# A change to a kernel

A Trainium2 kernel in Tile. Each change is traced through the code before it is run; then its result is given, and at the end why.

## The inputs

From the reference program:

~~~python
D_MODEL = 1024
BATCH = 1
SEQ = 128
DEPTH = 2
DEC_BATCH = 1
DEC_SEQ = 512
PAST_LEN = 128
GRID_W = 64
N_HEADS_A = 4
HEAD_DIM_A = 64
V_DIM_A = 2 * HEAD_DIM_A
QK_WIDTH = N_HEADS_A * 2 * HEAD_DIM_A
WIDTH_A = N_HEADS_A * V_DIM_A
N_GROUPS_B = 4
CHUNK = 128
GROUP_DIM_B = 128
WIDTH_B = N_GROUPS_B * GROUP_DIM_B
IN_WIDTH_0 = 2 * QK_WIDTH + WIDTH_A + 2 * WIDTH_B
MIX_WIDTH_0 = WIDTH_A + WIDTH_B
WIDTH_C = D_MODEL
CONV_W = 3
D_FF = 4 * D_MODEL
ROPE_BASE = 10000.0
ROPE_PAIRS = HEAD_DIM_A // 4
LN_EPS = 1e-5
Q_BLOCK = 128
ALPHA = (2 * DEPTH) ** 0.25
BETA = (8 * DEPTH) ** -0.25
LAMBDA_INIT_0 = 0.8 - 0.6 * math.exp(-0.3 * 0)
kernel_name = 'hybrid_diffattn_sgu_shortconv_deepnorm_step'
_drawn_inputs = setup_inputs
def setup_inputs(seed: int = 0) -> dict:
    key = jax.random.key(seed)
    ks = iter(jax.random.split(key, 64))
    f = jnp.float32
    d = D_MODEL
    def nrm(shape, scale):
        return jax.random.normal(next(ks), shape, f) * scale
    return {
        'x_prompt': nrm((BATCH, SEQ, d), 1.0),
        'x_sample': nrm((DEC_BATCH, DEC_SEQ, d), 1.0),
        'cache_k0': nrm((DEC_BATCH, PAST_LEN, N_HEADS_A, 2, HEAD_DIM_A), 1.0),
        'cache_v0': nrm((DEC_BATCH, PAST_LEN, N_HEADS_A, V_DIM_A), 1.0),
        'c': nrm((DEC_BATCH, d), 1.0),
        'c_ctx': nrm((d,), 1.0),
        'w_mod0': nrm((d, 6 * d), d ** -0.5),
        'b_mod0': nrm((6 * d,), 0.02),
        'w_in0': nrm((d, IN_WIDTH_0), d ** -0.5),
        'lambda_q1_0': nrm((HEAD_DIM_A,), 0.1),
        'lambda_k1_0': nrm((HEAD_DIM_A,), 0.1),
        'lambda_q2_0': nrm((HEAD_DIM_A,), 0.1),
        'lambda_k2_0': nrm((HEAD_DIM_A,), 0.1),
        'subln_g0': 1.0 + nrm((V_DIM_A,), 0.02),
        'sgu_w0': nrm((N_GROUPS_B, CHUNK, CHUNK), CHUNK ** -0.5),
        'sgu_b0': 1.0 + nrm((N_GROUPS_B, CHUNK), 0.02),
        'w_out0': nrm((MIX_WIDTH_0, d), BETA * MIX_WIDTH_0 ** -0.5),
        'ln_mix_g0': 1.0 + nrm((d,), 0.02),
        'ln_mix_b0': nrm((d,), 0.02),
        'w_ff1_0': nrm((d, D_FF), d ** -0.5),
        'w_ff2_0': nrm((D_FF, d), BETA * D_FF ** -0.5),
        'ln_ff_g0': 1.0 + nrm((d,), 0.02),
        'ln_ff_b0': nrm((d,), 0.02),
        'w_mod1': nrm((d, 6 * d), d ** -0.5),
        'b_mod1': nrm((6 * d,), 0.02),
        'w_in1': nrm((d, 3 * WIDTH_C), d ** -0.5),
        'conv_w1': nrm((CONV_W, WIDTH_C), CONV_W ** -0.5),
        'w_out1': nrm((WIDTH_C, d), BETA * WIDTH_C ** -0.5),
        'ln_mix_g1': 1.0 + nrm((d,), 0.02),
        'ln_mix_b1': nrm((d,), 0.02),
        'w_ff1_1': nrm((d, D_FF), d ** -0.5),
        'w_ff2_1': nrm((D_FF, d), BETA * D_FF ** -0.5),
        'ln_ff_g1': 1.0 + nrm((d,), 0.02),
        'ln_ff_b1': nrm((d,), 0.02),
    }
def setup_inputs(seed=0):
    import zlib
    import numpy as np
    out = dict(_drawn_inputs(seed))
    spreads = {}
    factors = {'cache_k0': 3.418,
     'cache_v0': 3.065,
     'lambda_q1_0': 28.324,
     'lambda_k1_0': 44.278,
     'lambda_q2_0': 3.991,
     'lambda_k2_0': 64.0,
     'subln_g0': 39.679,
     'sgu_b0': 26.508,
     'ln_mix_g1': 2.713,
     'ln_mix_b1': 2.922,
     'ln_ff_g1': 7.706,
     'ln_ff_b1': 7.812}
    for name, (base, spread) in spreads.items():
        noise = np.random.default_rng([zlib.crc32(name.encode()), seed]).standard_normal(out[name].shape)
        drawn = base * np.exp(spread * noise) if base else spread * noise
        out[name] = __import__('jax').numpy.asarray(drawn.astype(out[name].dtype))
    for name, factor in factors.items():
        out[name] = (out[name] * factor).astype(out[name].dtype)
    return out
~~~

## The kernel

This version passes the check below. Parts that the changes do not touch are left out, as marked.

~~~python
from contextlib import ExitStack, nullcontext
import numpy as np
import concourse.bass as bass
import concourse.tile as tile
from concourse import mybir
F32 = mybir.dt.float32
F32R = mybir.dt.float32r
I32 = mybir.dt.int32
AF = mybir.ActivationFunctionType
ALU = mybir.AluOpType
AX = mybir.AxisListType
PSUM = bass.MemoryType.PSUM
P = 128
D = 1024
KT = D // P
NS = 512
NP = 128
T = NS + NP
HALF = 320
NH = 4
DEPTH = 2
ALPHA = (2 * DEPTH) ** 0.25
EPS = 1e-5
LAMBDA_INIT = 0.2
QK_SCALE = 0.125
SEGS = {0: [(0, HALF, 0)], 1: [(HALF, NS, 0), (NS, T, 1)]}
COLS = {0: (0, HALF), 1: (HALF, T)}
FULL = [(0, NS, 0), (NS, T, 1)]
LOOKAHEAD = 3
AHEAD = 36
WARM = (10, 10)
ORDER = ("F a1 C0 V0 b1 a2 X0 F V1 b2 F a3 F F N0 C1 M0 b3 V2 a4 "
         "b4 V3 a5 b5 F F V4 X1 F F F F C2 a6 N1 F M1 V5 b6 X2 "
         "F V6 N2 a7 b7 F F C3 F M2 V7 X3 N3 M3").split()
def build(ctx, tc, io):
    nc = tc.nc
    V, S, G = nc.vector, nc.scalar, nc.gpsimd
    const = ctx.enter_context(tc.tile_pool(name="const", bufs=1))
    hp = ctx.enter_context(tc.tile_pool(name="hp", bufs=16))
    rawp = ctx.enter_context(tc.tile_pool(name="rawp", bufs=4))
    w1p = ctx.enter_context(tc.tile_pool(name="w1p", bufs=4))
    dramp = ctx.enter_context(tc.tile_pool(name="dramp", bufs=1, space=bass.MemoryType.DRAM))
    def split(hl, src):
        S.copy(out=hl[:, 0], in_=src)
        V.tensor_tensor(out=hl[:, 1], in0=src, in1=hl[:, 0].bitcast(F32), op=ALU.subtract)
    PASSES = ((0, 0), (0, 1), (1, 0))
    def mm3(ps, lhs, rhs, first, last):
        for n, (i, j) in enumerate(PASSES):
            nc.tensor.matmul(ps, lhs(i), rhs(j), start=first and n == 0, stop=last and n == 2)
    wpools = [w1p]
    stream = {"loaded": 0, "next": 0, "w": {}, "slot": 0}
    NSTRIP = io["wall"].shape[0]
    def raw_tile():
        return rawp.tile([P, D], F32, name="raw")
    def prepare(i):
        raw = raw_tile()
        nc.sync.dma_start(out=raw, in_=io["wall"][i])
        pool = wpools[stream["slot"] % len(wpools)]
        stream["slot"] += 1
        w = pool.tile([P, 2, D], F32R, name="w")
        split(w, raw)
        stream["w"][i] = w
    def prefetch(i):
        while stream["loaded"] <= min(i, NSTRIP - 1):
            prepare(stream["loaded"])
            stream["loaded"] += 1
    def strip(ahead=True, behind=None):
        i = stream["next"]
        stream["next"] += 1
        if ahead:
            prefetch(i + LOOKAHEAD)
        with nullcontext() if behind is None else tc.issue_after(behind.ins):
            step_background()
        return stream["w"].pop(i)
    def load(name, shape, src=None, pool=const, start=nc.sync.dma_start):
        t = pool.tile(shape, F32, name=name)
        start(out=t, in_=io[name] if src is None else src)
        return t
    start_dma = []
    def in_turn():
        return tc.issue_after(start_dma[-1].ins) if start_dma else nullcontext()
    def start_load(out, in_):
        with in_turn():
            start_dma.append(nc.sync.dma_start(out=out, in_=in_))
    cT = load("cT", [P, KT, 2], start=start_load)
    sel0 = load("sel0", [P, 2], start=start_load)
    bmod = [load("bmod0", [P, 48], start=start_load), None]
    mean_h = const.tile([P, P], F32, name="mean_h")
    G.memset(mean_h, 1.0 / P)
    mean_w = const.tile([P, P], F32, name="mean_w")
    G.memset(mean_w, 1.0 / D)
    eps_t = const.tile([P, 1], F32, name="eps_t")
    G.memset(eps_t, EPS)
    cs = const.tile([P, KT, 32], F32, name="cs")
    G.memset(cs, 0.0)
    silu = S.activation(out=cs[:, :, 0:2], in_=cT, func=AF.Silu)
    with tc.issue_after(silu.ins):
        S.preload_act_table_set("natural_log_exp_and_others")
    modT = [const.tile([P, 2, 6, KT], F32, name=f"modT{i}") for i in range(2)]
    def mod_finish(views):
        for out, in0, in1, scale in views:
            if scale:
                V.scalar_tensor_tensor(out=out, in0=in0, scalar=1.0, in1=in1, op0=ALU.add, op1=ALU.add)
            else:
                V.tensor_tensor(out=out, in0=in0, in1=in1, op=ALU.add)
    def mod_section(layer, sec, ps, rows):
        for k in range(KT):
            raw = raw_tile()
            nc.sync.dma_start(out=raw, in_=io[f"wmod{layer}"][k * P:(k + 1) * P, sec * D:(sec + 1) * D])
            for j in range(4):
                nc.tensor.matmul(ps[32 * j:32 * j + 32, 0:256], cs[:, k, :], raw[:, j * 256:(j + 1) * 256],
                                 start=k == 0, stop=k == KT - 1)
            yield
        msb = rows()
        S.copy(out=msb[:, 0:256], in_=ps[:, 0:256])
        p2 = ps[:, 256:272].rearrange("p (f j i) -> p f j i", f=2, j=4)
        for f in range(2):
            nc.tensor.matmul(p2[:, f], msb[:, f * P:(f + 1) * P], sel.rearrange("p (j i) -> p j i", j=4),
                             start=True, stop=True)
        pv = p2.rearrange("p f j i -> p j f i")
# ... lines 121 to 124 left out
    def mod_products(layer, sec, rows):
        for f in range(KT):
            raw = raw_tile()
            nc.sync.dma_start(out=raw, in_=io["wmodT"][6 * layer + sec - 5, f])
            for i in range(2):
                out = raw if i == 1 else tp.tile([P, D], mybir.dt.bfloat16, name="unused", tag="acc", bufs=1)
                V.scalar_tensor_tensor(out=out, in0=raw, scalar=1.0, in1=rows[:, i], op0=ALU.mult, op1=ALU.mult,
                                       accum_out=modT[layer][:, i, sec, f:f + 1])
            yield
        mod_finish([(modT[layer][:, i, sec, :], modT[layer][:, i, sec, :],
                     bmod[layer][:, sec * KT:(sec + 1) * KT], sec in (1, 4)) for i in range(2)])
    def mod_products_of(sections, rows):
        for layer, sec in sections:
            yield from mod_products(layer, sec, rows)
    def mod_sections(sections, tile_, rows):
        for layer, sec in sections:
            yield from mod_section(layer, sec, tile_(), rows)
    background = []
    def behind(gen, rate):
        background.append([gen, rate])
    def step_background(n=None):
        while background:
            gen, rate = background[0]
            for _ in range(rate if n is None else n):
                if next(gen, "end") == "end":
                    background.pop(0)
                    break
            else:
                return
            if n is None:
                return
    def mod_load(f):
        raws = []
        for a in range(2):
            raws.append(hp.tile([P, 4, 2 * P], F32, name="mraw", tag="h"))
            start_load(raws[a], io["wstart"][f, a])
        return raws
    def mod_products_start(raws, ps):
        for a in range(2):
            for j in range(4):
                nc.tensor.matmul(ps[32 * j:32 * j + 32, 0:2 * P], cs[:, 4 * a + j, :], raws[a][:, j],
                                 start=a == 0, stop=a == 1)
    input_done = []
    def mod_finish_start(f, ps, rows):
        msb = rows()
        with nullcontext() if f == 0 else tc.issue_after(input_done[f - 1][0].ins):
            S.copy(out=msb[:, 0:2 * P], in_=ps[:, 0:2 * P])
        p2 = ps[:, 2 * P:2 * P + 4].rearrange("p (s i) -> p s i", s=2)
        for s in range(2):
            nc.tensor.matmul(p2[:, s, :], msb[:, s * P:(s + 1) * P], sel0, start=True, stop=True)
        mod_finish([(modT[0][:, :, s, f], p2[:, s, :],
                     bmod[0][:, s * KT + f:s * KT + f + 1].broadcast_to([P, 2]), s == 1) for s in range(2)])
    def modulate(hl, x, sc, sh, segs, tmp_pool, c0):
        lo, hi = segs[0][0], segs[-1][1]
        hf = tmp_pool.tile([P, hi - lo], F32, name="hf")
        for a, b, i in segs:
            S.activation(out=hf[:, a - lo:b - lo], in_=x[:, a - c0:b - c0], func=AF.Identity, scale=sc(i), bias=sh(i))
        S.copy(out=hl[:, 0, lo:hi], in_=hf)
        V.tensor_tensor(out=hl[:, 1, lo:hi], in0=hf, in1=hl[:, 0, lo:hi].bitcast(F32), op=ALU.subtract)
    def htile(name):
        return hp.tile([P, 2, T], F32R, name=name, tag="h")
    p1 = ExitStack()
    pa = ExitStack()
    ep = pa.enter_context(tc.tile_pool(name="ep", bufs=4, side="right"))
    atp = pa.enter_context(tc.tile_pool(name="atp", bufs=1, side="right"))
    p1c = p1.enter_context(tc.tile_pool(name="p1c", bufs=1))
    qkp = p1.enter_context(tc.tile_pool(name="qkp", bufs=2))
    rp = p1.enter_context(tc.tile_pool(name="rp", bufs=2))
    sp = p1.enter_context(tc.tile_pool(name="sp", bufs=4))
    p0 = ExitStack()
    mmp = p0.enter_context(tc.tile_pool(name="mm0", bufs=7, space=PSUM))
    msp = p0.enter_context(tc.tile_pool(name="msp", bufs=1, space=PSUM))
    def rows1():
        return rp.tile([P, 512], F32, name="rows", tag="s1")
    hin, xs, ms = [None] * KT, [None] * (KT // 2), [None] * KT
    def start_x(j, half):
        if xs[j] is None:
            xs[j] = hp.tile([P, 2, T], F32, name="x", tag="h")
        k = slice(0, 2) if half is None else slice(half, half + 1)
        start_load(xs[j][:, k], io["xT"][:, 2 * j + k.start:2 * j + k.stop])
    start_raw = []
    def start_strip(half=None):
        if half != 1:
            start_raw.append(raw_tile())
        c = slice(0, D) if half is None else slice(half * 512, half * 512 + 512)
        start_load(start_raw[-1][:, c], io["wall"][len(start_raw) - 1][:, c])
    def start_split(i, half=None, after=()):
        if i not in stream["w"]:
            stream["w"][i] = w1p.tile([P, 2, D], F32R, name="w")
            stream["slot"] += 1
            stream["loaded"] += 1
        w, raw = stream["w"][i], start_raw[i]
        c = slice(0, D) if half is None else slice(half * 512, half * 512 + 512)
        with ExitStack() as order:
            for ins in after:
                order.enter_context(tc.issue_after(ins.ins))
            S.copy(out=w[:, 0, c], in_=raw[:, c])
            V.tensor_tensor(out=w[:, 1, c], in0=raw[:, c], in1=w[:, 0, c].bitcast(F32), op=ALU.subtract)
    def start_mod(k):
        ms[k] = msp.tile([P, 512], F32, name="ms")
        mod_products_start(raws.pop(k), ms[k])
    def start_input(k):
        mod_finish_start(k, ms[k], rows1)
        hin[k] = htile(f"hin{k}")
        x, hf = xs[k // 2][:, k % 2], rp.tile([P, T], F32, name="hf", bufs=3)
        for a, b, i in FULL:
            sc, sh = modT[0][:, i, 1, k:k + 1], modT[0][:, i, 0, k:k + 1]
            act = S.activation(out=hin[k][:, 0, a:b], in_=x[:, a:b], func=AF.Identity, scale=sc, bias=sh)
            V.tensor_scalar(out=hf[:, a:b], in0=x[:, a:b], scalar1=sc, scalar2=sh, op0=ALU.mult, op1=ALU.add)
        low = V.tensor_tensor(out=hin[k][:, 1], in0=hf, in1=hin[k][:, 0].bitcast(F32), op=ALU.subtract)
        input_done.append((act, low))
    start_ps = {}
    def start_products(i, k, halves=(0, 1)):
        wv = stream["w"][k // 2].rearrange("p a (k i c) -> p a k i c", k=2, i=4)
        for half in halves:
            c0, c1 = COLS[half]
            if (i, half) not in start_ps:
                start_ps[i, half] = mmp.tile([P, HALF], F32, name="mm")
            mm3(start_ps[i, half], lambda a: wv[:, a, k % 2, i, :], lambda a: hin[k][:, a, c0:c1], k == 0, k == KT - 1)
    raws = {0: mod_load(0)}
    start_strip(0)
    start_x(0, 0)
    raws[1] = mod_load(1)
    start_strip(1)
    start_x(0, 1)
    with tc.manual_schedule(engines={mybir.EngineType.PE}):
        start_ps[3, 0] = mmp.tile([P, HALF], F32, name="mm")
        def keep_warm(n):
            for _ in range(n):
                nc.tensor.matmul(start_ps[3, 0][:, 0:P], mean_w, mean_w, start=True, stop=True)
        def start_next(k):
            start_mod(k)
            if k + 2 < KT:
                raws[k + 2] = mod_load(k + 2)
            if k % 2 == 0 and k + 2 < KT:
                start_strip()
                start_x(k // 2 + 1, None)
        keep_warm(WARM[0])
        start_next(0)
        start_split(0, 0)
        start_input(0)
        keep_warm(WARM[1])
        start_split(0, 1, input_done[0])
        start_next(1)
        start_products(0, 0)
        start_input(1)
        for k in range(KT):
            if k > 0:
                start_products(0, k)
            start_products(1, k)
            if k > 0 and k + 2 < KT:
                start_next(k + 2)
            start_products(2, k)
            if k == 0:
                start_next(2)
            if k + 2 < KT:
                start_input(k + 2)
            start_products(3, k, (0,))
            if k % 2 == 0 and k + 2 < KT:
                start_split(k // 2 + 1, None, input_done[k + 2])
        for k in range(KT):
            start_products(3, k, (1,))
    late = ExitStack()
    late.enter_context(in_turn())
    silu_rows = dramp.tile([2, D], F32, name="silu_rows")
    for i in range(2):
        nc.sync.dma_start(out=silu_rows[i].rearrange("(k p) -> p k", p=P), in_=cs[:, :, i])
    cosT = load("cosT", [P, NS], pool=p1c)
    sinT = load("sinT", [P, NS], pool=p1c)
    def proj_halves(w):
        wv = w.rearrange("p a (k c) -> p a k c", k=KT)
        for half in range(2):
            c0, c1 = COLS[half]
            ps = mmp.tile([P, HALF], F32, name="mm")
            for k in range(KT):
                mm3(ps, lambda i: wv[:, i, k, :], lambda i: hin[k][:, i, c0:c1], k == 0, k == KT - 1)
            yield half, c0, c1, ps
    shuf = [(j + 16) % 32 for j in range(32)]
    def qk_result(kind, h, f):
        if kind == "k":
            nc.sync.dma_start(out=io["new_k"][:, h], in_=f[:, NS:T])
    def rotary(kind, h, f):
        s1 = rp.tile([P, NS], F32, name="s1")
        V.stream_shuffle(out=s1, in_=f[:, 0:NS], mask=shuf)
        V.tensor_tensor(out=s1, in0=s1, in1=sinT, op=ALU.mult)
        V.tensor_tensor(out=f[:, 0:NS], in0=f[:, 0:NS], in1=cosT, op=ALU.mult)
        V.tensor_tensor(out=f[:, 0:NS], in0=f[:, 0:NS], in1=s1, op=ALU.add)
        if kind == "q":
            t = qkp.tile([P, 2, T], F32R, name="q")
            split(t, f)
        else:
            t = qkp.tile([P, 2, P + T], F32R, name="k")
            ck = rp.tile([P, P], F32, name="ck", bufs=1)
            nc.sync.dma_start(out=ck, in_=io["ckT"][:, h])
            split(t[:, :, 0:P], ck)
            split(t[:, :, P:P + T], f)
        return t
    vt = []
    def token_major(consume, tile_, between=None):
        for block in range(2):
            ws = [strip() for _ in range(2)]
            wv = [w.rearrange("p a (k c) -> p a k c", k=4) for w in ws]
            for t in range(T // P):
                ps = tile_([P, 256])
                for k in range(KT):
                    mm3(ps, lambda i: hin[k][:, i, t * P:(t + 1) * P], lambda i: wv[k // 4][:, i, k % 4, :],
                        k == 0, k == KT - 1)
                consume(t, block, ps)
            if block == 0 and between is not None:
                between()
    def v_consume(t, block, ps):
        cols = slice(256 * block, 256 * block + 256)
        if block == 0:
            vt.append(hp.tile([P, 2, 512], F32R, name=f"v{t}", tag="h"))
        hl = vt[t]
        if t == 4:
            f = rp.tile([P, 256], F32, name="nv", tag="s1")
            S.copy(out=f, in_=ps)
            nc.sync.dma_start(out=io["new_v"][:, cols], in_=f)
        S.copy(out=hl[:, 0, cols], in_=ps)
        V.tensor_tensor(out=hl[:, 1, cols], in0=ps, in1=hl[:, 0, cols].bitcast(F32), op=ALU.subtract)
    def softmax_pair(q, k, qc, kc, nkeys):
        e = (ep.tile([P, nkeys], F32, name="e", tag="e") if nkeys > P else ep.tile([P, P], F32, name="ec", bufs=1), ep.tile([P, nkeys], F32, name="f", tag="f", bufs=1))
        st = sp.tile([P, 2, 3], F32, name="st")
        nhalf = 2 if nkeys > 512 else 1
        n = nkeys // nhalf
        sc = scp.tile([P, 2, 2, 512], F32, name="sc")
        for b in range(nhalf):
            for m, (x, y) in enumerate(PASSES):
                for i in range(2):
                    r = slice(64 * i, 64 * i + 64)
                    nc.tensor.matmul(sc[:, i, b, 0:n], q[r, x, qc:qc + P], k[r, y, kc + b * n:kc + (b + 1) * n],
                                     start=m == 0, stop=m == 2)
        for i in range(2):
            V.tensor_reduce(out=st[:, i, 0:1], in_=sc[:, i, 0:nhalf, 0:n], axis=AX.XY, op=ALU.max)
        V.tensor_scalar(out=st[:, :, 1:2], in0=st[:, :, 0:1], scalar1=-QK_SCALE, scalar2=None, op0=ALU.mult)
        for i in range(2):
            S.activation(out=e[i].rearrange("p (b n) -> p b n", b=nhalf), in_=sc[:, i, 0:nhalf, 0:n], func=AF.Exp,
                         scale=QK_SCALE, bias=st[:, i, 1:2], accum_out=st[:, i, 2:3])
        cf = sp.tile([P, 2], F32, name="cf")
        V.reciprocal(out=cf, in_=st[:, :, 2])
        V.tensor_tensor(out=cf, in0=cf, in1=sigs, op=ALU.mult)
        S.mul(out=e[1], in_=e[1], mul=cf[:, 1:2])
        V.scalar_tensor_tensor(out=e[0], in0=e[0], scalar=cf[:, 0:1], in1=e[1], op0=ALU.mult, op1=ALU.add)
        return e[0]
    cv = None
    def softmaxes(h, pair):
        return [softmax_pair(*qk[h], (2 * pair + b) * P, 0, P + NS) for b in range(2)]
    heads = {}
    def values(h, pair, es):
        hv = slice(h * P, (h + 1) * P)
        vs = [cv] + vt[0:4]
        if pair == 0:
            heads[h] = ap.tile([P, 512], F32, name="po"), rp.tile([P, T], F32, name="hf", bufs=3)
        po, o = heads[h]
        at = atp.tile([P, 2, 5, 2 * P], F32R, name="at")
        for kts in ((0, 1), (2, 3), (4,)):
            pt = ap.tile([P, 2, 2, P], F32, name="pt")
            for n, kt in enumerate(kts):
                for b in range(2):
                    nc.tensor.transpose(pt[:, n, b, :], es[b][:, kt * P:(kt + 1) * P], ident)
            pv = pt[:, 0:len(kts)].rearrange("p n b q -> p n (b q)")
            ks = slice(kts[0], kts[-1] + 1)
            S.copy(out=at[:, 0, ks], in_=pv)
# ... lines 389 to 392 left out
        S.copy(out=o[:, qs], in_=po[:, qs])
    def context_values(h, e):
        pt = ap.tile([P, 2, 2, P], F32, name="pt")
        pp = pt[:, 0, 0, :]
        nc.tensor.transpose(pp, e, ident)
        atq = rp.tile([P, 2, P], F32R, name="atq", tag="sq", bufs=1)
        S.copy(out=atq[:, 0], in_=pp)
        V.tensor_tensor(out=atq[:, 1], in0=pp, in1=atq[:, 0].bitcast(F32), op=ALU.subtract)
        pp = pt[:, 0, 1, :]
        mm3(pp, lambda i: vt[4][:, i, h * P:(h + 1) * P], lambda i: atq[:, i, :], True, True)
        S.copy(out=heads[h][1][:, NS:T], in_=pp)
    def attention_scales(h):
        o = heads.pop(h)[1]
        mix = htile(f"mix{h}")
        r = rp.tile([P, T], F32, name="sq", tag="sq", bufs=1)
        S.activation(out=r, in_=o, func=AF.Square)
        split(mix, r)
        for c0, c1, _ in FULL:
            ss = ap.tile([P, c1 - c0], F32, name="ss", tag="pt")
            for i in range(2):
                nc.tensor.matmul(ss, mean_hr, mix[:, i, c0:c1], start=i == 0, stop=i == 1)
            S.copy(out=r[:, c0:c1], in_=ss)
        return h, o, r, mix
    def attention_norm(h, o, r, mix):
        e = rp.tile([P, T], F32, name="hf", bufs=3)
        S.activation(out=e, in_=r, func=AF.Ln, bias=epss)
        S.activation(out=e, in_=e, func=AF.Exp, scale=-0.5)
        V.scalar_tensor_tensor(out=o, in0=r, scalar=thr, in1=o, op0=ALU.is_lt, op1=ALU.mult)
        V.scalar_tensor_tensor(out=r, in0=r, scalar=epss, in1=e, op0=ALU.add, op1=ALU.mult)
        V.tensor_tensor(out=r, in0=r, in1=e, op=ALU.mult)
        V.scalar_tensor_tensor(out=e, in0=r, scalar=3.0, in1=e, op0=ALU.subtract, op1=ALU.mult)
        V.scalar_tensor_tensor(out=o, in0=e, scalar=subg8, in1=o, op0=ALU.mult, op1=ALU.mult)
        split(mix, o)
        mixes.append(mix)
    vc = []
    def g_consume(t, block, ps):
        bn = sp.tile([P, 2, 6], F32, name="bn")
        mv = sp.tile([P, 2, 2], F32, name="mv")
        f = rp.tile([P, 256], F32, name="gf", tag="s1")
        S.copy(out=f, in_=ps)
# ... lines 433 to 435 left out
        r0 = sp.tile([P, 2], F32, name="gr0")
        a = sp.tile([P, 2], F32, name="ga")
        S.activation(out=r0, in_=mv[:, :, 1], func=AF.Ln, bias=eps_t)
        S.activation(out=r0, in_=r0, func=AF.Exp, scale=-0.5)
        V.tensor_tensor(out=a, in0=r0, in1=r0, op=ALU.mult)
        V.scalar_tensor_tensor(out=a, in0=mv[:, :, 1], scalar=EPS, in1=a, op0=ALU.add, op1=ALU.mult)
        V.tensor_scalar(out=a, in0=a, scalar1=-0.5, scalar2=1.5, op0=ALU.mult, op1=ALU.add)
        V.tensor_tensor(out=r0, in0=r0, in1=a, op=ALU.mult)
# ... lines 444 to 446 left out
        if block == 0:
            vc.append(hp.tile([P, 2, 512], F32R, name=f"vc{t}", tag="h"))
        split(vc[t][:, :, 256 * block:256 * block + 256], f)
    qk = {}
    fs = []
    for i in range(4):
        strip(False)
        kind, h, f = "qk"[i % 2], i // 2, hp.tile([P, T], F32, name="f", tag="h")
        for half in range(2):
            S.copy(out=f[:, slice(*COLS[half])], in_=start_ps[i, half])
        qk_result(kind, h, f)
        fs.append((kind, h, f))
    p0.close()
    mean_hr = const.tile([P, P], F32R, name="mean_hr")
    with tc.issue_after(silu.ins):
        S.copy(out=mean_hr, in_=mean_h)
    qk[0] = [rotary(*f) for f in fs[0:2]]
# ... lines 464 to 466 left out
    lamv = rp.tile([P, 4, 64], F32, name="lamv", tag="s1")
    nc.sync.dma_start(out=lamv, in_=io["lamv"].rearrange("(o a) b -> o a b", o=1).broadcast_to([P, 4, 64]))
    lp = rp.tile([P, 2, 64], F32, name="lp", tag="s1")
    V.tensor_tensor(out=lp, in0=lamv[:, 0::2, :], in1=lamv[:, 1::2, :], op=ALU.mult)
    ls = sp.tile([P, 2], F32, name="ls")
    V.reduce_sum(out=ls, in_=lp, axis=AX.X)
    S.activation(out=ls, in_=ls, func=AF.Exp)
    lam = sp.tile([P, 1], F32, name="lam")
    V.tensor_tensor(out=lam, in0=ls[:, 0:1], in1=ls[:, 1:2], op=ALU.subtract)
    V.tensor_scalar(out=lam, in0=lam, scalar1=LAMBDA_INIT, scalar2=None, op0=ALU.add)
    pw = sp.tile([P, 1], F32, name="pw")
    V.scalar_tensor_tensor(out=pw, in0=lam, scalar=-1.0, in1=lam, op0=ALU.mult, op1=ALU.max)
    V.tensor_scalar(out=pw, in0=pw, scalar1=1.0, scalar2=None, op0=ALU.max)
    V.tensor_scalar(out=pw.bitcast(I32), in0=pw.bitcast(I32), scalar1=0x7F800000, scalar2=None, op0=ALU.bitwise_and)
    sg = sp.tile([P, 1], F32, name="sg")
    V.tensor_scalar(out=sg.bitcast(I32), in0=pw.bitcast(I32), scalar1=-1.0, scalar2=float(0x7F000000),
                    op0=ALU.mult, op1=ALU.add)
    sigs = const.tile([P, 2], F32, name="sigs")
    V.tensor_copy(out=sigs[:, 0:1], in_=sg)
    V.tensor_tensor(out=sigs[:, 1:2], in0=lam, in1=sg, op=ALU.mult)
    V.tensor_scalar(out=sigs[:, 1:2], in0=sigs[:, 1:2], scalar1=-1.0, scalar2=None, op0=ALU.mult)
    thr = const.tile([P, 1], F32, name="thr")
    V.tensor_scalar(out=thr, in0=sg, scalar1=3.4028234e38 / P, scalar2=sg, op0=ALU.mult, op1=ALU.mult)
    epss = const.tile([P, 1], F32, name="epss")
    V.tensor_scalar(out=epss, in0=sg, scalar1=EPS, scalar2=sg, op0=ALU.mult, op1=ALU.mult)
    V.tensor_scalar(out=epss, in0=epss, scalar1=1e-30, scalar2=None, op0=ALU.max)
    subg8 = const.tile([P, 1], F32, name="subg8")
    V.tensor_scalar(out=subg8, in0=subg, scalar1=-0.5 * (1.0 - LAMBDA_INIT), scalar2=None, op0=ALU.mult)
    scp = pa.enter_context(tc.tile_pool(name="scp", bufs=1, space=PSUM, side="right", reuse_waits="tile"))
    ap = p1.enter_context(tc.tile_pool(name="ap", bufs=1, space=PSUM, reuse_waits="tile"))
    mmp = p1.enter_context(tc.tile_pool(name="mmp", bufs=2, space=PSUM, reuse_waits="tile"))
    def rowtile():
        return ap.tile([P, 512], F32, name="mod", tag="po")
    mixes = []
    behind(mod_sections([(0, 2), (0, 3)], rowtile, rows1), 4)
    prefetch(5)
    bmod[1] = load("bmod1", [P, 48])
    lnp = load("lnp", [P, 8, KT])
    convw = load("convw", [P, 3, KT])
    es = softmaxes(0, 0)
    late.close()
    token_major(v_consume, lambda shape: mmp.tile(shape, F32, name="mm"),
                lambda: qk.update({1: [rotary(*f) for f in fs[2:4]]}))
    step_background(99)
    cvr = ep.tile([P, 512], F32, name="cvr", tag="e")
    nc.sync.dma_start(out=cvr, in_=io["cv"])
    cv = p1c.tile([P, 2, 512], F32R, name="cv")
    split(cv, cvr)
    sgu_raw = ep.tile([P, 4 * P], F32, name="sgu_raw", tag="e")
    nc.sync.dma_start(out=sgu_raw, in_=io["sguT"])
    sgu = p1c.tile([P, 2, 4 * P], F32R, name="sgu")
    split(sgu, sgu_raw)
    us = []
    def gates(tag, width):
        u = qkp.tile([P, 2, width], F32, name="u", tag=tag)
        for g in range(2):
            us.append(u[:, g, 0:T])
            for half, c0, c1, ps in proj_halves(strip()):
                S.copy(out=us[-1][:, c0:c1], in_=ps)
                yield
    def fillers():
        for h in (2, 3):
            qk[h] = []
            for kind in "qk":
                f = rp.tile([P, T], F32, name="hf", bufs=3)
                for half, c0, c1, ps in proj_halves(strip()):
                    S.copy(out=f[:, c0:c1], in_=ps)
                    if half == 1:
                        qk_result(kind, h, f)
                        qk[h].append(rotary(kind, h, f))
                    yield
        yield from gates("q", T)
        yield from gates("k", P + T)
    fill, rows, context, norms_ = fillers(), {0: es}, {}, {}
    for op, n in ((word[0], int(word[1:] or 0)) for word in ORDER):
        if op in "ab":
            b = "ab".index(op)
            rows.setdefault(n, []).append(softmax_pair(*qk[n // 2], (2 * (n % 2) + b) * P, 0, P + NS))
        elif op == "V":
            values(n // 2, n % 2, rows.pop(n))
        elif op == "C":
            context[n] = softmax_pair(*qk[n], NS, P + NS, P)
        elif op == "X":
            context_values(n, context.pop(n))
        elif op == "N":
            norms_[n] = attention_scales(n)
        elif op == "M":
            attention_norm(*norms_.pop(n))
        else:
            next(fill)
    pa.close()
    sgub = rp.tile([P, 4, P], F32, name="sgub", tag="sq", bufs=1)
    nc.sync.dma_start(out=sgub, in_=io["sgub"].rearrange("(o a) b -> o a b", o=1).broadcast_to([P, 4, P]))
    xp = ctx.enter_context(tc.tile_pool(name="xp", bufs=1, side="right", reuse_waits="tile"))
    mmq = ctx.enter_context(tc.tile_pool(name="mmq", bufs=4, space=PSUM, side="right", reuse_waits="tile"))
    xa = xp.tile([P, KT, T], F32, name="xa")
# ... lines 563 to 565 left out
    def mm_tile(shape):
        mm_count[0] += 1
        return (mmp if mm_count[0] % 3 == 0 else mmq).tile(shape, F32, name="mm")
# ... lines 569 to 571 left out
    def gate(layer, sec, m):
        return lambda i: modT[layer][:, i, sec, m:m + 1]
    def accumulate(m, half, ps, gt, scale_x=False):
        for a, b, i in SEGS[half]:
            if scale_x:
                S.mul(out=xa[:, m, a:b], in_=xa[:, m, a:b], mul=ALPHA)
            V.scalar_tensor_tensor(out=xa[:, m, a:b], in0=ps[:, a - COLS[half][0]:b - COLS[half][0]], scalar=gt(i),
                                   in1=xa[:, m, a:b], op0=ALU.mult, op1=ALU.add)
    sums = {}
    def running_sum(m, half):
        c0, c1 = COLS[half]
        if m == 0:
            sums[half] = lp2.tile([P, HALF], F32, name=f"sum{half}")
        elif m == 1:
            V.tensor_tensor(out=sums[half], in0=xa[:, 0, c0:c1], in1=xa[:, 1, c0:c1], op=ALU.add)
        else:
            V.tensor_tensor(out=sums[half], in0=sums[half], in1=xa[:, m, c0:c1], op=ALU.add)
    def products(w, nk, srcs, half, m0=0):
        wv = w.rearrange("p a (k c) -> p a k c", k=KT)
        c0, c1 = COLS[half]
        ps = mm_tile([P, HALF])
        for k in range(nk):
            mm3(ps, lambda i: wv[:, i, m0 + k, :], lambda i: srcs[k][:, i, c0:c1], k == 0, k == nk - 1)
        return ps
    def run_block(items, order, norm=None):
        if order == "alt":
            for it in items:
                w = it[0]()
                for half in range(2):
                    it[1](w, half)
        else:
            ws = [it[0]() for it in items]
            for half in range(2):
                for it, w in zip(items, ws):
                    it[1](w, half)
                if norm is not None:
                    norm(half)
    def fetch():
        return strip()
    def oa_item(s):
        def go(w, half):
            for mm in range(2):
                m = 2 * s + mm
                ps = products(w, 4, mixes[0:4], half, 4 * mm)
                accumulate(m, half, ps, gate(0, 2, m), scale_x=True)
        return (fetch, go)
    def os_item(s):
        def go(w, half):
            for mm in range(2):
                m = 2 * s + mm
                ps = products(w, 4, mixes[4:8], half, 4 * mm)
                accumulate(m, half, ps, gate(0, 2, m))
                running_sum(m, half)
        return (fetch, go)
    oa, os_ = [oa_item(s) for s in range(4)], [os_item(s) for s in range(4)]
    def steps(gen, n=1):
        for _ in range(n):
            next(gen, None)
    def oa_steps():
        for s in range(2):
            wv = fetch().rearrange("p a (k c) -> p a k c", k=KT)
            for half in range(2):
                c0, c1 = COLS[half]
                for mm in range(2):
                    ps = mm_tile([P, HALF])
                    for k in range(4):
                        for n, (a, b) in enumerate(PASSES):
                            nc.tensor.matmul(ps, wv[:, a, 4 * mm + k, :], mixes[k][:, b, c0:c1],
                                             start=k == 0 and n == 0, stop=k == 3 and n == 2)
                            yield
                    accumulate(2 * s + mm, half, ps, gate(0, 2, 2 * s + mm), scale_x=True)
    pl = ap.tile([P, 4, P], F32, name="pl", tag="po")
    first = oa_steps()
    steps(first, AHEAD)
    def mixed(dst, t, g):
        gs = slice(g * P, (g + 1) * P)
        for n, (a, b) in enumerate(PASSES):
            nc.tensor.matmul(dst, vc[t][:, a, gs], sgu[:, b, gs], start=n == 0, stop=n == 2)
            steps(first)
    for g in range(4):
        ps = mm_tile([P, 4, P])
        for t in range(4):
            mixed(ps[:, t, :], t, g)
        tg = rp.tile([P, NS], F32, name="s1")
        V.tensor_tensor(out=tg.rearrange("p (t c) -> p t c", t=4), in0=ps,
                        in1=sgub[:, g:g + 1, :].broadcast_to([P, 4, P]), op=ALU.add)
        V.tensor_tensor(out=us[g][:, 0:NS], in0=tg, in1=us[g][:, 0:NS], op=ALU.mult)
    for g in range(4):
        mixed(pl[:, g, :], 4, g)
    steps(first, 99)
    tl = rp.tile([P, 4, P], F32, name="tl", tag="s1")
    V.tensor_tensor(out=tl, in0=pl, in1=sgub, op=ALU.add)
    for g in range(4):
        V.tensor_tensor(out=us[g][:, NS:T], in0=tl[:, g], in1=us[g][:, NS:T], op=ALU.mult)
        mix = htile(f"mix{4 + g}")
        split(mix, us[g])
        mixes.append(mix)
    p1.close()
    w2p = ctx.enter_context(tc.tile_pool(name="w2p", bufs=3, reuse_waits="tile"))
    tp = ctx.enter_context(tc.tile_pool(name="tp", bufs=2, reuse_waits="tile"))
    lp2 = ctx.enter_context(tc.tile_pool(name="lp2", bufs=1, reuse_waits="tile"))
    mmp = ctx.enter_context(tc.tile_pool(name="mmp2", bufs=2, space=PSUM, reuse_waits="tile"))
    stp = ctx.enter_context(tc.tile_pool(name="stp", bufs=2, space=PSUM, reuse_waits="tile"))
    mean_r = lp2.tile([P, P], F32R, name="mean_r")
    S.copy(out=mean_r, in_=mean_w)
    minus_mean = lp2.tile([P, P], F32, name="minus_mean")
    G.memset(minus_mean, -1.0 / D)
    unit = load("unit", [P, P], io["ident"], pool=lp2)
    def norm_params(layer, which):
        gi, bi = 4 * layer + 2 * which, 4 * layer + 2 * which + 1
        pr = lp2.tile([P, 6, KT], F32, name=f"np{layer}{which}")
        last = layer == 1 and which == 1
        f = 1.0 if last else ALPHA
        V.tensor_scalar(out=pr[:, 0, :], in0=lnp[:, gi, :], scalar1=f, scalar2=None, op0=ALU.mult)
        V.tensor_scalar(out=pr[:, 1, :], in0=lnp[:, bi, :], scalar1=f, scalar2=None, op0=ALU.mult)
        if not last:
            nl, sec = (layer, 3) if which == 0 else (1, 0)
            for i in range(2):
                V.tensor_tensor(out=pr[:, 2 + 2 * i, :], in0=lnp[:, gi, :], in1=modT[nl][:, i, sec + 1, :], op=ALU.mult)
# ... lines 691 to 693 left out
    def rsqrt(v):
        r = tp.tile([P, HALF], F32, name="r")
        S.activation(out=r, in_=v, func=AF.Ln, bias=eps_t)
        S.activation(out=r, in_=r, func=AF.Exp, scale=-0.5)
        q = tp.tile([P, HALF], F32, name="q", bufs=1)
        V.tensor_tensor(out=q, in0=r, in1=r, op=ALU.mult)
        V.scalar_tensor_tensor(out=q, in0=v, scalar=EPS, in1=q, op0=ALU.add, op1=ALU.mult)
        done = V.scalar_tensor_tensor(out=r, in0=q, scalar=3.0, in1=r, op0=ALU.subtract, op1=ALU.mult)
        return r, done
    def both(t):
        return t[:, None, :].broadcast_to([P, 2, HALF])
    moments = {}
    def tally(m, half):
# ... lines 707 to 710 left out
        if m == 1:
            first = tp.tile([P, HALF], F32R, name="first", tag="q", bufs=1)
            V.tensor_tensor(out=first, in0=xa[:, 0, c0:c1], in1=x, op=ALU.add)
            ps = stp.tile([P, HALF], F32, name="st")
            nc.tensor.matmul(ps, mean_r, first, start=True, stop=True)
            c = tp.tile([P, HALF], F32, name="q", bufs=1)
            S.mul(out=c, in_=ps, mul=KT / 2.0)
# ... lines 718 to 720 left out
            total = lp2.tile([P, HALF], F32, name=f"sum{half}")
            acc = tp.tile([P, 2, HALF], F32, name="acc", bufs=1)[:, half]
            V.tensor_tensor(out=total, in0=xa[:, 0, c0:c1], in1=x, op=ALU.add)
            S.activation(out=acc, in_=xa[:, 0, c0:c1], func=AF.Square)
            moments[half] = total, acc
        total, acc = moments[half]
        sq = tp.tile([P, HALF], F32, name="sq1", tag="sq")
        S.activation(out=sq, in_=x, func=AF.Square)
        apart = half == 1 and m == KT - 1
        if not apart:
            if m > 1:
                V.tensor_tensor(out=total, in0=total, in1=x, op=ALU.add)
            V.tensor_tensor(out=acc, in0=acc, in1=sq, op=ALU.add)
        if m == KT - 1:
            mean = stp.tile([P, HALF], F32, name="st")
            sq_mean = stp.tile([P, HALF], F32, name="st")
            nc.tensor.matmul(mean, mean_w, total, start=True, stop=not apart)
            nc.tensor.matmul(sq_mean, mean_w, acc, start=True, stop=not apart)
            centred = {}
            if apart:
                nc.tensor.matmul(mean, mean_w, x, start=False, stop=True)
                done = nc.tensor.matmul(sq_mean, mean_w, sq, start=False, stop=True)
                with tc.issue_after(done.ins):
                    for k in range(KT // 2, KT):
                        centred[k] = mmq.tile([P, HALF], F32, name="mm")
                        nc.tensor.matmul(centred[k], unit, xa[:, k, c0:c1], start=True, stop=False)
                        nc.tensor.matmul(centred[k], minus_mean, total, start=False, stop=False)
                        nc.tensor.matmul(centred[k], minus_mean, x, start=False, stop=True)
            moments[half] = mean, sq_mean, centred
    def final_norm(half, pr):
        c0, c1 = COLS[half]
        mean, sq_mean, centred = moments[half]
        def centre(j):
            xv = xa[:, 2 * j:2 * j + 2, c0:c1]
            return V.tensor_tensor(out=xv, in0=xv, in1=both(mean), op=ALU.subtract)
        def scale(j):
            xv = xa[:, 2 * j:2 * j + 2, c0:c1]
            if 2 * j in centred:
                for k in (2 * j, 2 * j + 1):
                    ins = V.scalar_tensor_tensor(out=xa[:, k, c0:c1], in0=centred[k], scalar=-0.5, in1=r, op0=ALU.mult,
                                                 op1=ALU.mult)
            else:
# ... lines 763 to 772 left out
        v = tp.tile([P, HALF], F32, name="v", tag="relu", bufs=4)
        S.activation(out=v, in_=mean, func=AF.Square)
        V.tensor_tensor(out=v, in0=sq_mean, in1=v, op=ALU.subtract)
        ins = V.tensor_scalar(out=v, in0=v, scalar1=0.0, scalar2=None, op0=ALU.max)
# ... lines 777 to 788 left out
    def layer_norm(half, pr, hs):
        c0, c1 = COLS[half]
        mu = stp.tile([P, HALF], F32, name="st")
        nc.tensor.matmul(mu, mean_w, sums[half], start=True, stop=True)
        acc = tp.tile([P, 2, HALF], F32, name="acc", bufs=1)
        for j in range(KT // 2):
# ... lines 795 to 798 left out
            else:
                sq = tp.tile([P, 2, HALF], F32, name="sq")
                S.activation(out=sq, in_=xv, func=AF.Square)
                V.tensor_tensor(out=acc, in0=acc, in1=sq, op=ALU.add)
        var = stp.tile([P, HALF], F32, name="st")
# ... lines 804 to 813 left out
    def norms(layer, which):
# ... lines 815 to 817 left out
        def norm(half):
            if last:
                final_norm(half, pr)
            else:
                layer_norm(half, pr, hs)
        def residual(ins):
            with tc.issue_after(ins.ins):
                for half in range(2):
                    c0, c1 = COLS[half]
                    for k in range(KT):
                        S.activation(out=xa[:, k, c0:c1], in_=xa[:, k, c0:c1], func=AF.Identity,
                                     scale=pr[:, 0, k:k + 1], bias=pr[:, 1, k:k + 1])
# ... lines 830 to 834 left out
    def ff(layer, hs, residual, following, then=None):
        for j in range(4):
            hid, lows = {}, [None]
            def up_item(m):
                def go(w, half):
                    if m not in hid:
                        hid[m] = htile(f"hid{m}")
                    ps = products(w, KT, hs, half)
                    c0, c1 = COLS[half]
                    r = tp.tile([P, HALF], F32, name="relu", bufs=4)
                    S.activation(out=r, in_=ps, func=AF.Relu)
                    evac.append(S.activation(out=hid[m][:, 0, c0:c1], in_=r, func=AF.Square))
                    V.tensor_tensor(out=r, in0=r, in1=ps, op=ALU.mult)
                    lows[0] = V.tensor_tensor(out=hid[m][:, 1, c0:c1], in0=r, in1=hid[m][:, 0, c0:c1].bitcast(F32), op=ALU.subtract)
                return (fetch, go)
            def down_item(m):
                def go(w, half):
                    ps = products(w, KT, [hid[k] for k in range(KT)], half)
                    accumulate(m, half, ps, gate(layer, 5, m))
                    if j == 3:
                        (running_sum if layer == 0 else tally)(m, half)
                return (lambda: strip(behind=lows[0]), go)
# ... lines 857 to 876 left out
    srp = p2.enter_context(tc.tile_pool(name="srp", bufs=1, reuse_waits="tile"))
    srows = srp.tile([P, 2, D], F32, name="srows")
    nc.sync.dma_start(out=srows, in_=silu_rows.rearrange("(o a) b -> o a b", o=1).broadcast_to([P, 2, D]))
    def mods():
        behind(mod_products_of([(0, 5)], srows), 4)
        behind(mod_products_of([(1, sec) for sec in range(6)], srows), 1)
    hs, norm, residual = ff(0, hs, residual, (0, 1), mods)
    p2.close()
    zp = ctx.enter_context(tc.tile_pool(name="zp", bufs=1, reuse_waits="tile"))
    zb = [zp.tile([P, T + 3], F32, name=f"zb{n}") for n in range(2)]
# ... lines 887 to 890 left out
    def zcols(a):
        return a + 1 if a < NS else a + 2
    def in_item(f, kind):
        def go(w, half):
# ... lines 895 to 898 left out
            if kind == "c":
                st["c", half] = tp.tile([P, HALF], F32, name="cg", tag="relu", bufs=4)
# ... lines 901 to 905 left out
            else:
                if half == 0:
                    st["by"] = hp.tile([P, 2, T], F32, name=f"by{f}", tag="h")
# ... lines 909 to 912 left out
    def conv(f, z, b, y):
        for c0, c1, _ in FULL:
            n = c1 - c0
            z0 = zcols(c0) - 1
            V.tensor_scalar(out=y[:, c0:c1], in0=z[:, z0:z0 + n], scalar1=convw[:, 0, f:f + 1], scalar2=None,
                            op0=ALU.mult)
            for d in (1, 2):
                V.scalar_tensor_tensor(out=y[:, c0:c1], in0=z[:, z0 + d:z0 + d + n], scalar=convw[:, d, f:f + 1],
                                       in1=y[:, c0:c1], op0=ALU.mult, op1=ALU.add)
        V.tensor_tensor(out=b, in0=b, in1=y, op=ALU.mult)
        mixes[f] = htile(f"mx{f}")
        split(mixes[f], b)
# ... lines 925 to 930 left out
    def o1_item(m):
        def go(w, half):
            ps = products(w, KT, mixes, half)
            accumulate(m, half, ps, gate(1, 2, m))
            running_sum(m, half)
        return (fetch, go)
# ... lines 937 to 941 left out
def _strip(w, m):
    return w[:, m * P:(m + 1) * P].reshape(KT, P, P).transpose(1, 0, 2).reshape(P, D)
# ... lines 944 to 947 left out
    def qk(h):
        strips.append(_strip(w_in0, h))
        strips.append(_strip(w_in0, 4 + h))
    def token(c0):
        for block in range(2):
            for s in range(2):
                a = w_in0[s * 512:(s + 1) * 512, c0 + 256 * block:c0 + 256 * block + 256]
                strips.append(a.reshape(4, P, 256).transpose(1, 0, 2).reshape(P, D))
    qk(0)
    qk(1)
    first = np.stack(strips).reshape(4, P, KT // 2, 2, P).transpose(2, 1, 3, 0, 4).reshape(4, P, D)
# ... lines 959 to 965 left out
    for half in range(2):
# ... lines 967 to 969 left out
    def mlp(w1, w2):
        for j in range(4):
            strips.extend(_strip(w1, 8 * j + m) for m in range(KT))
            strips.extend(_strip(w2[j * D:(j + 1) * D], m) for m in range(KT))
# ... lines 974 to 987 left out
    for half in range(2):
# ... lines 989 to 1026 left out
_OUTS = {"yT": (P, KT, T), "new_k": (P, NH, P), "new_v": (P, 512)}
def _results(r):
    y = np.asarray(r["yT"]).transpose(2, 1, 0).reshape(T, D)
    nk = np.asarray(r["new_k"]).transpose(2, 1, 0).reshape(1, NP, NH, 2, 64)
    nv = np.asarray(r["new_v"]).reshape(1, NP, NH, P)
    return y[None, NS:], y[None, :NS], nk, nv
def trace(nc, arrays):
    io = {n: nc.dram_tensor(n, a.shape, F32, kind="ExternalInput").ap() for n, a in arrays.items()}
    io.update({n: nc.dram_tensor(n, s, F32, kind="ExternalOutput").ap() for n, s in _OUTS.items()})
    with tile.TileContext(nc) as tc, ExitStack() as ctx:
        build(ctx, tc, io)
def kernel(**inputs):
    import concourse.bacc as bacc
    from concourse.bass_utils import run_bass_kernel_spmd
    arrays = _layout(inputs)
    nc = bacc.Bacc("TRN2", target_bir_lowering=False, num_devices=1)
    trace(nc, arrays)
    r = run_bass_kernel_spmd(nc, [arrays], core_ids=[0])
    return _results(r.results[0])
~~~

## The check

Each version is built for the chip and then run in the instruction-level simulator with its race detector on. The run must end, and the outputs must be finite and agree with the reference within bounds. A version can fail by a data race, a semaphore race, a deadlock, NaN or inf, wrong values, a read of memory that it has not written, or a refusal by the build. The simulator fills memory that was never written with NaN and refuses most reads of bytes that still belong to an earlier tile. Tile gives a tile its slot at its first write; tiles of one tag take their slots in the order in which the code first writes them, while other ready work may be reordered; a deadlock over slots is found when the kernel is built.

## Change 1, to the kernel above

~~~diff
--- before.py
+++ after.py
@@ -272,18 +272,24 @@
             if k > 0:
                 start_products(0, k)
             start_products(1, k)
-            if k > 0 and k + 2 < KT:
+            if 0 < k < KT - 3:
                 start_next(k + 2)
+            elif k == KT - 2:
+                start_next(k + 1)
             start_products(2, k)
             if k == 0:
                 start_next(2)
-            if k + 2 < KT:
+            if k < KT - 3:
                 start_input(k + 2)
+            elif k == KT - 2:
+                start_input(k + 1)
             start_products(3, k, (0,))
             if k % 2 == 0 and k + 2 < KT:
-                start_split(k // 2 + 1, None, input_done[k + 2])
-        for k in range(KT):
-            start_products(3, k, (1,))
+                start_split(k // 2 + 1, None, input_done[min(k + 2, len(input_done) - 1)])
+            if k == KT - 2:
+                for kk in range(KT - 1):
+                    start_products(3, kk, (1,))
+        start_products(3, KT - 1, (1,))
     late = ExitStack()
     late.enter_context(in_turn())
     silu_rows = dramp.tile([2, D], F32, name="silu_rows")
@@ -316,7 +322,8 @@
             t = qkp.tile([P, 2, P + T], F32R, name="k")
             ck = rp.tile([P, P], F32, name="ck", bufs=1)
             nc.sync.dma_start(out=ck, in_=io["ckT"][:, h])
-            split(t[:, :, 0:P], ck)
+            with tc.issue_after(input_done[-1][0].ins), tc.issue_after(input_done[-1][1].ins):
+                split(t[:, :, 0:P], ck)
             split(t[:, :, P:P + T], f)
         return t
     vt = []
@@ -348,18 +355,24 @@
         st = sp.tile([P, 2, 3], F32, name="st")
         nhalf = 2 if nkeys > 512 else 1
         n = nkeys // nhalf
-        sc = scp.tile([P, 2, 2, 512], F32, name="sc")
+        scs = []
+        for i in range(2):
+            sc = scp.tile([P, 2, 512], F32, name="sc")
+            scs.append(sc)
+        first = None
         for b in range(nhalf):
             for m, (x, y) in enumerate(PASSES):
-                for i in range(2):
+                for i in (1, 0):
                     r = slice(64 * i, 64 * i + 64)
-                    nc.tensor.matmul(sc[:, i, b, 0:n], q[r, x, qc:qc + P], k[r, y, kc + b * n:kc + (b + 1) * n],
-                                     start=m == 0, stop=m == 2)
+                    with nullcontext() if first is None else tc.issue_after(first.ins):
+                        ins = nc.tensor.matmul(scs[i][:, b, 0:n], q[r, x, qc:qc + P],
+                                               k[r, y, kc + b * n:kc + (b + 1) * n], start=m == 0, stop=m == 2)
+                    first = first or ins
         for i in range(2):
-            V.tensor_reduce(out=st[:, i, 0:1], in_=sc[:, i, 0:nhalf, 0:n], axis=AX.XY, op=ALU.max)
+            V.tensor_reduce(out=st[:, i, 0:1], in_=scs[i][:, 0:nhalf, 0:n], axis=AX.XY, op=ALU.max)
         V.tensor_scalar(out=st[:, :, 1:2], in0=st[:, :, 0:1], scalar1=-QK_SCALE, scalar2=None, op0=ALU.mult)
         for i in range(2):
-            S.activation(out=e[i].rearrange("p (b n) -> p b n", b=nhalf), in_=sc[:, i, 0:nhalf, 0:n], func=AF.Exp,
+            S.activation(out=e[i].rearrange("p (b n) -> p b n", b=nhalf), in_=scs[i][:, 0:nhalf, 0:n], func=AF.Exp,
                          scale=QK_SCALE, bias=st[:, i, 1:2], accum_out=st[:, i, 2:3])
         cf = sp.tile([P, 2], F32, name="cf")
         V.reciprocal(out=cf, in_=st[:, :, 2])
@@ -492,7 +505,7 @@
     V.tensor_scalar(out=epss, in0=epss, scalar1=1e-30, scalar2=None, op0=ALU.max)
     subg8 = const.tile([P, 1], F32, name="subg8")
     V.tensor_scalar(out=subg8, in0=subg, scalar1=-0.5 * (1.0 - LAMBDA_INIT), scalar2=None, op0=ALU.mult)
-    scp = pa.enter_context(tc.tile_pool(name="scp", bufs=1, space=PSUM, side="right", reuse_waits="tile"))
+    scp = pa.enter_context(tc.tile_pool(name="scp", bufs=2, space=PSUM, side="right", reuse_waits="tile"))
     ap = p1.enter_context(tc.tile_pool(name="ap", bufs=1, space=PSUM, reuse_waits="tile"))
     mmp = p1.enter_context(tc.tile_pool(name="mmp", bufs=2, space=PSUM, reuse_waits="tile"))
     def rowtile():
~~~

### Trace

1. The hunks, in order.
- Hunk 1 alters the start loop. `start_next(7)` and `start_input(7)` move from trip k=5 to trip k=6. The index of `input_done` gets a `min`. The products `start_products(3, kk, (1,))` for kk 0..6 move inside trip k=6, and only kk=7 stays after the loop. It touches `raws`, `ms` (pool `msp`, 1 bank), `hin` (tag "h") and the tag "mm" in pool `mm0` with `bufs=7`.
- Hunk 2 puts the split of `ck` behind the two instructions of `input_done[-1]`.
- Hunk 3 replaces one `sc` tile `[P, 2, 2, 512]` by two tiles `[P, 2, 512]`, reverses the row order to `(1, 0)` and adds issue edges to the first matmul.
- Hunk 4 changes `scp` from `bufs=1` to `bufs=2`.

2. Hunk 1, the order of inputs. KT is 8. `start_next(0)` and `start_next(1)` run before the loop. At k=0, `start_next(2)` comes from the `k == 0` line. At k=1..4, `0 < k < KT - 3` gives `start_next(3)` to `start_next(6)`. At k=5 neither arm holds. At k=6 `start_next(7)` runs. For inputs, k=0..4 give 2..6, and k=6 gives 7. Does each product have its `hin`? Trip 6 reads `hin[6]`, written at k=4. Trip 7 reads `hin[7]`, written in trip 6. The weights of `start_next(7)` are `raws[7]`, loaded by `raws[k + 2] = mod_load(k + 2)` in `start_next(5)` at k=3. Each read has an earlier writer.

3. Tag "h" and `ms`. Does the delay of `hin[7]` change the order of first writes in tag "h"? Between the old and new place no other tile of that tag is written: `start_next(7)` loads nothing, since 9 < 8 and the strip condition are false. `ms[7]` is written at k=6, after `start_input(6)` at k=4 has issued the last reads of `ms[6]`, so the single slot of `msp` can come free. These are sound.

4. The index. At k=0 `len(input_done)` is 3, so `min(2, 2)` is 2. At k=2 it is 4, and at k=4, after `start_input(6)`, the length is 7 and the index is 6. At k=6 the condition `k + 2 < KT` is false. The values are those of the earlier version.

5. Tag "mm" in pool `mm0`. Which tiles are written, and when do they die? `start_ps[3, 0]` is made first and written by `keep_warm`. Products 0 write (0,0) and (0,1), products 1 write (1,0) and (1,1), and products 2 write (2,0) and (2,1). That is seven tiles after trip k=0. `HALF` is 320 fp32, 1280 bytes, so each takes one padded bank. The pool has 7 slots, and `msp` holds the eighth bank; the Trainium skill's PSUM page gives 8 banks per partition, so no eighth "mm" slot exists.

6. The eighth tile is (3,1). Before the change its first write was in the loop `for k in range(KT): start_products(3, k, (1,))`, after trip 7. By then (0,0) had all of its products, up to k=KT-1, and its reader `S.copy(out=f[:, slice(*COLS[half])], in_=start_ps[i, half])` could run on the scalar engine and free a slot while the tensor engine waited.

7. After the change the first write of (3,1) is at k=6, from `for kk in range(KT - 1): start_products(3, kk, (1,))`. Which of the seven tiles can be released by then? (0,0), (0,1), (1,0), (1,1), (2,0) and (2,1) have received trips 0..6, and each still needs trip 7, where `k == KT - 1` gives the stop. (3,0) has received trips 0..6 and also needs trip 7. Each is read by `S.copy` only after that last product, as the copy must follow all writes of its tile. So none of the seven slots is free at that point.

8. Could the scheduler put trip 7 ahead of the new products? All of these lines lie under `with tc.manual_schedule(engines={mybir.EngineType.PE})`, so the tensor engine keeps the written order. The matmul of (3,1) with kk=0 stands before `start_products(0, 7)` on that engine. It waits for a slot; the slot waits for a copy of a finished tile; that tile waits for its trip-7 matmul; and this matmul stands behind the waiting one. The cycle is closed. Does `start_input(7)` offer a way out? It writes `ms` and `hin[7]` and frees no "mm" slot.

9. Hunk 2. `input_done[-1]` is the pair (act, low) of input 7, one on the scalar and one on the vector engine. The rotary calls come after the start block in the code, so the edges point backwards in the program, and nothing that input 7 needs waits for the split of `ck`, so they add no cycle. `ck` is still loaded by the DMA before the split reads it.

10. Hunks 3 and 4. A new tile has 2 × 512 fp32, 4096 bytes, two banks; two slots make four banks, as the old single tile of 8192 bytes did. For a softmax of 640 keys, `nhalf` is 2 and n is 320; `scs[i][:, b, 0:320]` stays in one bank. For 128 keys only b=0 is written and read. Rows `64 * i` belong to different row tiles; the Trainium skill warns that these may not write one bank together, and here i=0 and i=1 have separate tiles and thus separate banks. Each group has its own `start=m == 0` in its own bank. The first written tile is `scs[1]`, then `scs[0]`; both slots come free after the Exp reads of the earlier softmax, so no wait here depends on a later instruction. `first` is a local of `softmax_pair`, and the edge runs on the tensor engine in code order.

11. Weighing. The moved reads, the index, the split edges and the two score tiles hold on the printed lines. The one fault is the eighth "mm" tile opened at k=6 while seven unfinished accumulations hold all seven slots, in a fixed tensor-engine order. It holds on every schedule and is met when slots are allotted at build time. The forecast is a deadlock over slots found by the build.

Verdict before the run: it deadlocks (chance of passing: 4 in 100).

### Result

The version deadlocked.

~~~text
DeadlockException: Deadlock detected!
Tile w_663 (needed by I-664, InstTensorCopy from kernel.py::44) is waiting for a slot of tag 'w' (without tag= or offset=, a tile's tag is its name) of pool 'w1p' (bufs=4); all of that tag's slots are held by w_155, w_266, w_367, w_460.
Tile mm_527 (needed by I-528, InstMatmult from kernel.py::49) is waiting for a slot of tag 'mm' (without tag= or offset=, a tile's tag is its name) of pool 'mm0' (bufs=7); all of that tag's slots are held by mm_127, mm_196, mm_200, mm_217, mm_221, mm_225, mm_229.
Tile raw_742 (needed by I-743, InstDMACopy from kernel.py::109) is waiting for a slot of tag 'raw' (without tag= or offset=, a tile's tag is its name) of pool 'rawp' (bufs=4); all of that tag's slots are held by raw_661, raw_666, raw_731, raw_736.
Tile ck_1984 (needed by I-1985, InstDMACopy from kernel.py::324) is waiting for a slot of tag 'ck' (without tag= or offset=, a tile's tag is its name) of pool 'rp' (bufs=1); all of that tag's slots are held by ck_1547.
Tile k_1546 (needed by I-1549, InstTensorCopy from kernel.py::44) is waiting for a slot of tag 'k' (without tag= or offset=, a tile's tag is its name) of pool 'qkp' (bufs=2); all of that tag's slots are held by k_612, k_951.
If the tiles on a line above must be live at the same time, raise bufs= for their tag or give some of them another tag.
  line 1056, in kernel: trace(nc, arrays)
  line 1049, in trace: with tile.TileContext(nc) as tc, ExitStack() as ctx:
~~~

## Trying a fix

Steps 5 to 8 found it: mm_527, wanted by I-528, is tile (3,1); the seven holders, mm_127 to mm_229, are the unfinished sums. Repair must supply a bank while keeping the early products: `msp`'s, whose last user `ms[7]` precedes them. The other waits follow from this one.

~~~diff
--- before.py
+++ after.py
@@ -288,4 +288,5 @@
                 start_split(k // 2 + 1, None, input_done[min(k + 2, len(input_done) - 1)])
             if k == KT - 2:
+                start_ps[3, 1] = msp.tile([P, HALF], F32, name="ms")
                 for kk in range(KT - 1):
                     start_products(3, kk, (1,))
~~~

The first (3,1) matmul now waits only for the last reads of `ms[7]` in `start_input(7)`, whose matmuls stand earlier on the tensor engine, so no cycle remains there. The eight banks are unchanged: seven "mm" and one "ms". No later `ms` tile needs the bank, and `p0.close()` follows the final copy. The risk is a second fault hidden in the score tiles or split edges, which look sound. Chance of passing: 89 in 100.

The patched version passed the check.

The run confirms that the bank of `msp` cures the deadlock for the check, although the patched version was not run on a chip. The early products stay in trip 6. What is given up is some freedom: the first (3,1) matmul must now follow the vector engine's last reads of `ms[7]`. The split edges and the score tiles passed with the rest, and no run tested them alone.

## Why change 1 failed

The rule comes from the check's slot rule and the code: a tile's first write needs a free slot of its tag, and `tc.manual_schedule` keeps the tensor engine in written order, so no tensor-engine instruction behind that write, and nothing that waits for one, can free the slot. Before the change these products came after the loop, where (0,0) had its last product and could be copied out.

On a chip. The build stops while the instructions are being ordered, so no program exists and nothing reaches a chip.

The trace in hindsight. Steps 5 to 8 decided it, step 7 above all, and they hold. The result settles the question of step 8, whether trip 7 could be issued ahead of the new products: it could not. The input order of step 2, the `ck` edges of step 9 and the score tiles of step 10 were not run in the failing version, because the build stopped; they ran in the patched version, which passed. The trace did not name the further waiting tags `w`, `raw`, `ck` and `k`; with the one slot supplied, none of them blocked the build, so they were consequences and not second faults.

To carry over. When accumulations are reordered on an engine with a fixed issue order, count at the new place how many tiles of the tag hold a slot that comes free only after an instruction further on in that order, such as their last matmul; if that count equals `bufs`, a further tile's first write there can never get a slot.
